# A change to a kernel

A Trainium2 kernel in Tile. Each change is traced through the code before it is run; then its result is given, and at the end why.

## The inputs

From the reference program:

~~~python
D_MODEL = 1024
BATCH = 1
SEQ = 512
DEPTH = 1
CHUNK = 64
EPS = 1e-6
D_MIX = D_MODEL
D_A = D_MIX // 2
A_HEADS = 4
A_HEAD_DIM = D_A // A_HEADS
GMLP_BLOCK = 128
D_B = D_MIX - D_A
B_HEADS = 4
B_KEY_DIM = D_B // B_HEADS
B_VAL_DIM = D_B // B_HEADS
D_BK = B_HEADS * B_KEY_DIM
D_BV = B_HEADS * B_VAL_DIM
D_IN = 2 * D_A + 2 * D_BK + 2 * D_BV
N_GROUPS = 4
EXPERTS_PER_GROUP = 8
N_EXPERTS = N_GROUPS * EXPERTS_PER_GROUP
TOP_K_IN_GROUP = 2
D_EXPERT = D_MODEL // 2
MOE_BLOCK = 256
DEPTH_2 = 2
N_MIXERS = 4
CONV_WIDTH = 3
CONV_DIM = D_MODEL
DIL_WINDOWS = (128, 512, 2048)
DIL_RATES = (1, 4, 16)
DIL_HEADS = 8
DIL_HEAD_DIM = D_MODEL // DIL_HEADS
DIL_DIM = DIL_HEADS * DIL_HEAD_DIM
SWA_HALF = 128
SWA_Q_HEADS = 16
SWA_KV_HEADS = 4
SWA_HEAD_DIM = 64
SWA_DIM = SWA_Q_HEADS * SWA_HEAD_DIM
DIFF_HEADS = 8
DIFF_HEAD_DIM = D_MODEL // (2 * DIFF_HEADS)
DIFF_DIM = DIFF_HEADS * 2 * DIFF_HEAD_DIM
Q_BLOCK = 128
ROPE_THETA = 10000.0
NORM_EPS = 1e-6
SUBLN_EPS = 1e-5
def setup_inputs(seed=0):
    out = dict(first_inputs(seed))
    for name, value in second_inputs(seed + 1).items():
        if name != "x":
            out[name + "_2"] = value
    return out
def setup_inputs(seed=0):
    import zlib
    import numpy as np
    out = dict(_drawn_inputs(seed))
    spreads = {}
    factors = {'gmlp_v_gain': 2.936,
     'hgrn_lower_bounds': 4.022,
     'b_group_router': 6.424,
     'b_expert_router': 3.454,
     'norm_g_2': 5.666,
     'final_g_2': 2.822}
    for name, (base, spread) in spreads.items():
        noise = np.random.default_rng([zlib.crc32(name.encode()), seed]).standard_normal(out[name].shape)
        drawn = base * np.exp(spread * noise) if base else spread * noise
        out[name] = __import__('jax').numpy.asarray(drawn.astype(out[name].dtype))
    for name, factor in factors.items():
        out[name] = (out[name] * factor).astype(out[name].dtype)
    return out
~~~

## The kernel

This version passes the check below. Parts that the changes do not touch are left out, as marked.

~~~python
from collections import deque
from functools import partial
from contextlib import ExitStack
import concourse.bass as bass
import concourse.tile as tile
from concourse import mybir
from concourse._compat import with_exitstack
F32 = mybir.dt.float32
F32R = mybir.dt.float32r
BF = mybir.dt.bfloat16
I32 = mybir.dt.int32
AF = mybir.ActivationFunctionType
OP = mybir.AluOpType
AX = mybir.AxisListType
PSUM = bass.MemoryType.PSUM
S, D = 512, 1024
KT = D // 128
NT = S // 128
NE, NG, EPG = 32, 4, 8
CAP = 64
NEXTRA = 8
NPAIR = NE // 2
HEADS = 8
EPS = 1e-6
BIG = 1.0e6
NEG = -1.0e30
SLOTS = 21
@with_exitstack
def kernel_body(
# ... lines 30 to 32 left out
    w_out, norm2_gain, w_group_router, b_group_router, w_expert_router, b_expert_router,
    w_gate, w_up, w_down, final_gain, c_2, norm_g_2, w_mod_2, b_mod_2, conv_w_in_2, conv_k_2,
    conv_w_out_2, dil_w_in_2, dil_w_out_2, final_g_2, rope_cos, rope_sin, out,
    dbg=None,
):
    nc = tc.nc
    V, A, P, T = nc.vector, nc.scalar, nc.gpsimd, nc.tensor
    dbg = dbg or {}
    cp = ctx.enter_context(tc.tile_pool(name="const", bufs=1))
    wp = ctx.enter_context(tc.tile_pool(name="big", bufs=SLOTS))
    sp = ctx.enter_context(tc.tile_pool(name="small", bufs=2))
    pp = ctx.enter_context(tc.tile_pool(name="psum", bufs=8, space=PSUM))
    ctx.enter_context(tc.manual_schedule())
    live = [0]
    def W(shape, dt=F32, name="w"):
        live[0] += 1
        return wp.tile(shape, dt, tag="w", name=name)
    def free(*ts):
        live[0] -= len(ts)
    def bank(shape=(128, 512), name="ps"):
        return pp.tile(list(shape), F32, tag="b", name=name)
    def mm(o, l, r, start, stop):
        T.matmul(o, l, r, start=start, stop=stop)
    specs = []
    loaded, parts, wlive = {}, {}, [0]
    at = {"load": 0, "split": 0, "taken": 0, "reserve": 2, "ahead": 2, "depth": 2, "most": SLOTS}
    def want(src, shape, cut=True):
        specs.append((src, shape, cut))
        return len(specs) - 1
    def emit_load():
        j = at["load"]
        src, shape, _ = specs[j]
        loaded[j] = W(shape, name="ld")
        wlive[0] += 0 if specs[j][2] else 1
        nc.sync.dma_start(loaded[j], src)
        at["load"] = j + 1
    def emit_split(cuts=1):
        j = at["split"]
        while at["load"] <= j:
            emit_load()
        _, shape, cut = specs[j]
        at["split"] = j + 1
        if cut:
            raw = loaded.pop(j)
            hi = W(shape, F32R, name="hi")
            lo = W(shape, F32R, name="lo")
            parts[j] = (hi, lo)
            n = shape[1] // cuts
            for a in range(cuts):
                r = slice(a * n, (a + 1) * n)
                A.activation(hi[:, r], raw[:, r], AF.Copy)
                V.tensor_tensor(lo[:, r], raw[:, r], hi[:, r].bitcast(F32), op=OP.subtract)
                if a == cuts - 1:
                    free(raw)
                yield
    def pump():
        while (at["load"] < len(specs) and at["load"] - at["split"] < at["depth"]
               and live[0] < SLOTS - at["reserve"] and wlive[0] < at["most"]):
            emit_load()
    def presplit():
        j = at["split"]
        if j < at["load"] and j < at["taken"] + at["ahead"] and live[0] < SLOTS - 1 and specs[j][2]:
            for _ in emit_split():
                pass
    def get(j):
        while at["split"] <= j:
            for _ in emit_split():
                pass
        at["taken"] = j + 1
        return parts.pop(j) if specs[j][2] else loaded.pop(j)
    side, back = deque(), deque()
    def step(queue):
        while queue:
            try:
                next(queue[0])
                return
            except StopIteration:
                queue.popleft()
    def drain(queue=side):
        while queue:
            step(queue)
    def feat_spec(src, c0):
        return want(src[:, c0:c0 + 256].rearrange("(k p) f -> p k f", p=128), [128, 8, 256])
    def tok_spec(src, c0, order=(0, 1)):
        return [want(src[a * 512:(a + 1) * 512, c0:c0 + 512].rearrange("(k p) f -> p k f", p=128),
                     [128, 4, 512]) for a in order]
    xr = x[0].rearrange("(t p) d -> p t d", p=128)
    h = cp.tile([128, NT, D], F32, name="h")
# ... lines 121 to 129 left out
    for t in range(NT):
        nc.sync.dma_start(h[:, t, :], xr[:, t, :])
        if t == 0:
            nc.sync.dma_start(g1[:, 0, :], norm1_gain[0:1, :].to_broadcast([128, D]))
            emit_load()
    ident = cp.tile([128, 128], F32, name="ident")
    ones = cp.tile([128, 128], F32, name="ones")
    jp = cp.tile([128, 128], F32, name="jp")
    P.iota(jp, pattern=[[1, 128]], base=0, channel_multiplier=-1, allow_small_or_imprecise_dtypes=True)
    V.tensor_scalar(ident, jp, 0.0, None, op0=OP.is_equal)
    mhalf = cp.tile([128, 8], F32, name="mhalf")
    V.memset(mhalf, -0.5)
    def rstd(out, ss, n, eps, w):
        P.tensor_scalar(out, ss, 1.0 / n, eps, op0=OP.mult, op1=OP.add)
        P.tensor_tensor(out, out, mhalf[:, :w], op=OP.pow)
    class Split:
        def __init__(self):
            self.t = {}
        def quad(self, a):
            if a not in self.t:
                self.t[a] = [W([128, 4, 512], F32R, name=n) for n in ("ah", "al")]
            return self.t[a]
        def __getitem__(self, k):
            hi, lo = self.quad(k // 4)
            return hi[:, k % 4, :], lo[:, k % 4, :]
        def free(self):
            for t in self.t.values():
                free(*t)
    def sumsq(t, src, out, junk):
        if t % 4 == 2:
            V.scalar_tensor_tensor(junk[:, 1, :], src, 1.0, src, op0=OP.mult, op1=OP.mult, accum_out=out)
        else:
            A.activation(junk[:, 0, :], src, AF.Square, accum_out=out)
    def turn_split(dst, half, t, src):
        pt = bank()
        c = slice(t * 128, (t + 1) * 128)
        for k in range(4):
            T.transpose(pt[:, k * 128:(k + 1) * 128], src[:, k * 128:(k + 1) * 128], ident)
        p3 = pt.rearrange("p (k s) -> p k s", k=4)
        hi, lo = dst.quad(half)
        A.activation(hi[:, :, c], p3, AF.Copy)
        V.tensor_tensor(lo[:, :, c], p3, hi[:, :, c].bitcast(F32), op=OP.subtract)
    LB, NB2, BS, NGC, BM, CK, CC = 0, 8, 16, 20, 36, 84, 108
    NROW = 116
    rows = cp.tile([NROW, 128], F32, name="rows")
    cols = cp.tile([128, NROW], F32, name="cols")
    ph = ExitStack()
    hp_ = ph.enter_context(tc.tile_pool(name="phase1", bufs=1))
    smask = hp_.tile([128, 512], F32, name="smask")
    cm_f = hp_.tile([128, 128], F32, name="cm_f")
    cmask = hp_.tile([128, 128], I32, name="cmask")
    sv = hp_.tile([128, 4, 2, 4], F32, name="sv")
    so = hp_.tile([128, 4, 4, 2], F32, name="so")
    dec = hp_.tile([128, 4, 8], F32, name="dec")
    lbt = hp_.tile([128, 6, 4], F32, name="lbt")
    lb, oml = lbt[:, 0, :], lbt[:, 1, :]
    RUN = 6
    def run_group(ps, terms, first=True, last=True):
        terms = list(terms)
        for n, (l, r) in enumerate(terms):
            mm(ps, l, r, first and n == 0, last and n == len(terms) - 1)
            if n % RUN == RUN - 1:
                yield
    def passes(pairs):
        for lh, ll, rh, rl in pairs:
            yield lh, rh
            yield lh, rl
            yield ll, rh
    def feat_job(j, act, evac, m0):
        hi, lo = get(j)
        for m in range(2):
            ps = bank()
            c = slice(m * 128, (m + 1) * 128)
            yield from run_group(ps, passes(
                (hi[:, k, c], lo[:, k, c], *act[k]) for k in range(KT)))
            evac(m0 + m, ps)
        free(hi, lo)
    def half_pass(ps, w, act, t, a, first, last):
        c = slice(t * 128, (t + 1) * 128)
        return run_group(ps, passes(
            (act[4 * a + k][0][:, c], act[4 * a + k][1][:, c], w[0][:, k, :], w[1][:, k, :])
            for k in range(4)), first, last)
    def tok_job(js, act, evac, order=(0, 1)):
        ps = {}
        for n, a in enumerate(order):
            w = get(js[n])
            for t in range(NT):
                if n == 0:
                    ps[t] = bank()
                yield from half_pass(ps[t], w, act, t, a, n == 0, n == 1)
                if n == 1:
                    evac(t, ps[t])
            free(*w)
    def tile_job(js, act, evac, order=(0, 1)):
        wts = [get(j) for j in js]
        for t in range(NT):
            ps = bank()
            for n, a in enumerate(order):
                yield from half_pass(ps, wts[n], act, t, a, n == 0, n == 1)
            evac(t, ps)
        free(*[b for w in wts for b in w])
    def drive(gen, every=2, back_every=2):
        n = 0
        for _ in gen:
            n += 1
            pump()
            presplit()
            if n % every == 0:
                step(side)
            if n % back_every == 0:
                step(back)
    mods = {}
    def mod_task(l, eng):
        acc = W([128, 2, D], name="acc")
        m = cp.tile([128, 24], F32, name=f"mod{l}")
        wms = deque()
        todo = [(part, n) for part in range(3) for n in range(4)]
        def load(part, n):
            wm = W([128, 2, D], name="wm")
            eng.dma_start(wm, w_mod_2[l, n * 256:(n + 1) * 256, part * D:(part + 1) * D]
                          .rearrange("(k p) f -> p k f", p=128))
            wms.append(wm)
        load(*todo[0])
        for i, (part, n) in enumerate(todo):
            if i + 1 < len(todo):
                load(*todo[i + 1])
            yield
            wm = wms.popleft()
            dst = acc[:, part % 2, :]
            for k in range(2):
                s = cs[:, 2 * n + k:2 * n + k + 1]
                if n + k == 0:
                    V.tensor_scalar(dst, wm[:, k, :], s, None, op0=OP.mult)
                else:
                    V.scalar_tensor_tensor(dst, wm[:, k, :], s, dst, op0=OP.mult, op1=OP.add)
                yield
            free(wm)
            if n == 3:
                for _ in range(3):
                    yield
                pc = bank()
                for j in range(8):
                    mm(pc[:, j:j + 1], dst[:, j * 128:(j + 1) * 128], ones[:, 0:1], True, True)
                b = BM + 24 * l + 8 * part
                V.tensor_tensor(m[:, 8 * part:8 * part + 8], pc[:, :8], cols[:, b:b + 8], op=OP.add)
                yield
        V.scalar_tensor_tensor(m[:, 8:16], m[:, 8:16], 1.0, cols[:, NGC + 8 * l:NGC + 8 * l + 8],
                               op0=OP.add, op1=OP.mult)
        mods[l] = (m[:, 0:8], m[:, 8:16], m[:, 16:24])
        free(acc)
        yield
    def gate_rows(l, gb):
        for a in range(2):
            pt = bank()
            for k in range(4):
                T.transpose(pt[:, k * 128:(k + 1) * 128], mods[l][2][:, 4 * a + k:4 * a + k + 1].to_broadcast([128, 128]), ident)
            A.activation(gb[:, a * 512:(a + 1) * 512], pt, AF.Copy)
    cs = cp.tile([128, 8], F32, name="cs")
    xs = [W([128, 2, D], name="xs") for _ in range(2)]
    junk = W([128, 2, D], name="junk")
    ss1 = cp.tile([128, 8], F32, name="ss1")
    nT = Split()
    def norm1(t):
        x_t = xs[t // 2][:, t % 2, :]
        sumsq(t, h[:, t, :], ss1[:, t:t + 1], junk)
        rstd(ss1[:, 4 + t:5 + t], ss1[:, t:t + 1], D, EPS, 1)
        V.scalar_tensor_tensor(x_t, h[:, t, :], ss1[:, 4 + t:5 + t], g1[:, 0, :], op0=OP.mult, op1=OP.mult)
    def turn1(t):
        for half in range(2):
            turn_split(nT, half, t, xs[t // 2][:, t % 2, half * 512:(half + 1) * 512])
    for pos, n, ap in (
            [(LB, 8, hgrn_lower_bounds.rearrange("l (r c) -> (l r) c", c=128)),
# ... lines 302 to 305 left out
            + [(CK, 24, conv_k_2[0].rearrange("j (r c) -> (j r) c", c=128)),
               (CC, 8, c_2[0].rearrange("(r c) -> r c", c=128))]):
        nc.sync.dma_start(rows[pos:pos + n, :], ap)
    rowg = W([128, 4, 512], name="rowg")
    ws = rowg[:, 2, :].rearrange("p (g j) -> p g j", g=4)
    wsT = rowg[:, 3, :].rearrange("p (g j) -> p g j", g=4)
    nc.sync.dma_start(rowg[:, 0, :], gmlp_v_gain[0:1, :].to_broadcast([128, 512]))
    nc.sync.dma_start(rowg[:, 1, :], hgrn_out_gain[0:1, :].to_broadcast([128, 512]))
    nc.sync.dma_start(ws, gmlp_w_s[0].rearrange("g i j -> i g j"))
    pump()
    norm1(0)
    turn1(0)
    norm1(1)
    for _ in emit_split(2):
        pass
    turn1(1)
    at["ahead"] = 0
    def start():
        for t in range(2, NT):
# ... lines 325 to 337 left out
        V.tensor_scalar(cm_f, jp, 0.0, None, op0=OP.is_ge)
# ... lines 339 to 358 left out
    IV = W([128, 4, 512], name="iv")
    def ev_i(t, ps):
        A.activation(IV[:, t, :], ps, AF.Copy)
    drive(tok_job(j_i, nT, ev_i), every=1)
    drain()
    free(*xs, junk, g1)
    HA, HB = {}, {}
    HO = W([128, 4, 512], name="ho")
    def ev_f(m, ps):
        F, K = HA[m // 2][:, m % 2, :], HA[m // 2][:, 2 + m % 2, :]
        A.activation(F, ps, AF.Sigmoid)
        V.tensor_scalar(F, F, oml[:, m:m + 1], lb[:, m:m + 1], op0=OP.mult, op1=OP.add)
        V.tensor_scalar(K, F, -1.0, 1.0, op0=OP.mult, op1=OP.add)
    def ev_q(m, ps):
        Q = HB[m // 2][:, m % 2, :]
        A.activation(Q, ps, AF.Sigmoid)
        V.tensor_tensor(Q, ps, Q, op=OP.mult)
    def ch(ap):
        return ap.rearrange("p (c s) -> p c s", s=64)
    hgrn_done = []
    def hgrn(a):
# ... lines 380 to 401 left out
        for _ in range(8):
# ... lines 403 to 405 left out
        SC, KDT = ([hd[:, i + l, :] for l in range(2)] for i in (0, 2))
        ST = W([128, 2, 8, 128], name="st")
# ... lines 408 to 439 left out
        for l in range(2):
# ... lines 441 to 455 left out
            sq = sp.tile([128, 512], F32, name="sq", tag="sq")
# ... lines 457 to 469 left out
    GV = W([128, 4, 512], name="gv")
    def ev_v(t, ps):
        gv = GV[:, t, :]
        A.activation(gv, ps, AF.Gelu)
        sq = sp.tile([128, 512], F32, name="sq", tag="sq")
        A.activation(sq, gv, AF.Square)
        V.tensor_reduce(sv[:, t, 0, :], sq.rearrange("p (g e) -> p g e", e=128), axis=AX.X, op=OP.add)
        rstd(sv[:, t, 1, :], sv[:, t, 0, :], 128, EPS, 4)
        g3 = gv.rearrange("p (g e) -> p g e", e=128)
        V.tensor_tensor(g3, g3, sv[:, t, 1, :, None].to_broadcast([128, 4, 128]), op=OP.mult)
        V.tensor_tensor(gv, gv, rowg[:, 0, :], op=OP.mult)
    drive(tok_job(j_v, nT, ev_v), every=1)
    MX = W([128, 4, 512], name="mx")
    def gmlp_mix():
        for n in range(4):
            pm = bank()
            for g in range(4):
                c = slice(g * 128, (g + 1) * 128)
                mm(pm[:, c], wsT[:, g, :], GV[:, n, c], True, True)
            V.tensor_tensor(MX[:, n, :].rearrange("p (g e) -> p g e", e=128),
                            pm.rearrange("p (g e) -> p g e", e=128),
                            cols[:, BS:BS + 4, None].to_broadcast([128, 4, 128]), op=OP.add)
            yield
        free(GV)
    side.append(gmlp_mix())
    cT = Split()
    def ev_g(t, ps):
        while len(hgrn_done) < 2:
            step(side)
        sg = sp.tile([128, 512], F32, name="sg", tag="sg")
        A.activation(sg, ps, AF.Sigmoid)
        V.tensor_tensor(sg, sg, ps, op=OP.mult)
        V.tensor_tensor(sg, sg, rowg[:, 1, :], op=OP.mult)
        V.tensor_tensor(HO[:, t, :], HO[:, t, :], sg, op=OP.mult)
    drive(tok_job(j_g, nT, ev_g))
    free(IV)
    def cat_b():
        yield
        yield
        for t in range(NT):
            turn_split(cT, 1, t, HO[:, t, :])
            yield
        free(HO)
    side.append(cat_b())
    def cat_a(t):
        yield
        turn_split(cT, 0, t, MX[:, t, :])
        yield
    def ev_u(t, ps):
        gu = sp.tile([128, 512], F32, name="gu", tag="sg")
        A.activation(gu, ps, AF.Gelu)
        V.tensor_tensor(MX[:, t, :], MX[:, t, :], gu, op=OP.mult)
        side.append(cat_a(t))
    drive(tok_job(j_u, nT, ev_u), every=1)
# ... lines 524 to 536 left out
    def moe_get(j):
        at["split"] = at["taken"] = j + 1
        while at["load"] <= j:
            emit_load()
        return loaded.pop(j)
    ph.close()
    ph = ExitStack()
    rp = ph.enter_context(tc.tile_pool(name="phase2", bufs=1))
    def small(shape, name, dt=F32):
        return rp.tile(shape, dt, name=name)
# ... lines 547 to 549 left out
    P.iota(io32, pattern=[[0, NT], [1, NE]], base=0, channel_multiplier=0, allow_small_or_imprecise_dtypes=True)
# ... lines 551 to 553 left out
    P.iota(io256, pattern=[[1, 256]], base=0, channel_multiplier=0, allow_small_or_imprecise_dtypes=True)
    pcol = small([128, NPAIR + NEXTRA], "pcol", F32)
    P.iota(pcol, pattern=[[128, NPAIR + NEXTRA]], base=0, channel_multiplier=1, allow_small_or_imprecise_dtypes=True)
# ... lines 557 to 559 left out
    V.tensor_scalar(tri_b, jp, 0.0, None, op0=OP.is_gt)
# ... lines 561 to 566 left out
    hH = [W([128, 2, D], F32R, name="hH") for _ in range(2)]
    hL = [W([128, 2, D], F32R, name="hL") for _ in range(2)]
    ss2 = small([128, 3, NT], "ss2")
    lg = small([128, NT, NG + NE], "lg")
    def route_half(t, a):
        c = slice(a * 512, (a + 1) * 512)
        sq = sp.tile([128, 512], F32, name="sq", tag="sq")
        A.activation(sq, h[:, t, c], AF.Square, accum_out=ss2[:, a, t:t + 1])
        pt = bank()
        for k in range(4):
            T.transpose(pt[:, k * 128:(k + 1) * 128], h[:, t, (4 * a + k) * 128:(4 * a + k + 1) * 128], ident)
        nr = sp.tile([128, 4, 128], F32, name="nr", tag="sg")
# ... lines 579 to 594 left out
    def split_in(t):
        r = ss2[:, 2, t:t + 1]
        H = hH[t // 2][:, t % 2, :]
        A.activation(H, h[:, t, :], AF.Copy, scale=r)
        V.scalar_tensor_tensor(hL[t // 2][:, t % 2, :], h[:, t, :], r, H.bitcast(F32), op0=OP.mult, op1=OP.subtract)
    def ev_o(a):
        def ev(t, ps):
            c = slice(a * 512, (a + 1) * 512)
            V.tensor_tensor(h[:, t, c], h[:, t, c], ps, op=OP.add)
            side.append(route_half(t, a))
        return ev
    at["depth"], at["reserve"], at["most"] = 30, 4, 8
    drive(tok_job(j_o[0], cT, ev_o(0), (1, 0)), every=1)
# ... lines 608 to 610 left out
    drive(tile_job(j_o[1], cT, ev_o(1), (1, 0)), every=1)
# ... lines 612 to 616 left out
    drain()
    def bc(ap, shape):
        return ap.to_broadcast(shape)
    gl = lg[:, :, 0:NG]
# ... lines 621 to 624 left out
    ga, gb = small([128, NT, NG], "ga"), small([128, NT, NG], "gb")
    ea, eb = small([128, NT, NE], "ea"), small([128, NT, NE], "eb")
    on1 = [small([128, NT, NE], f"on{c}") for c in range(2)]
    mb = small([128, NT, NE], "mb", BF)
    def first_max(src, n, io, m, idx, oh, tmp):
        V.tensor_reduce(m, src, axis=AX.X, op=OP.max)
        V.tensor_tensor(tmp, src, bc(m[:, :, None], [128, NT, n]), op=OP.is_equal)
        V.scalar_tensor_tensor(tmp, tmp, -100.0, io, op0=OP.mult, op1=OP.add)
        V.tensor_reduce(idx, tmp, axis=AX.X, op=OP.min)
        V.tensor_tensor(oh, io100, bc(idx[:, :, None], [128, NT, n]), op=OP.is_equal) if n == NE else \
            V.tensor_tensor(oh, io100[:, :, :NG], bc(idx[:, :, None], [128, NT, n]), op=OP.is_equal)
# ... lines 636 to 646 left out
    V.tensor_tensor(mb, on1[0], on1[1], op=OP.add)
# ... lines 648 to 663 left out
    V.tensor_tensor(sl, sl, rk, op=OP.add)
    V.tensor_scalar(ov, rk, float(CAP), BIG, op0=OP.is_ge, op1=OP.mult)
    V.tensor_tensor(sl, sl, ov, op=OP.add)
    V.tensor_reduce(gs, gb, axis=AX.X, op=OP.add)
    V.tensor_tensor(tq, mx[:, 1, :], mx[:, 0, :], op=OP.subtract)
    A.activation(w2, tq, AF.Exp)
    V.tensor_scalar(w1, w2, 1.0, None, op0=OP.add)
    V.tensor_tensor(w1, w1, gs, op=OP.mult)
    V.reciprocal(w1, w1)
    V.tensor_tensor(w2, w2, w1, op=OP.mult)
    RW = W([128, 4, 512], name="RW")
    def rows_of(n, src):
        pt = bank()
        for t in range(NT):
            T.transpose(pt[:, t * 128:(t + 1) * 128], bc(src[:, t:t + 1], [128, 128]), ident)
        if n % 2:
            A.activation(RW[:, n, :], pt, AF.Copy)
        else:
            V.tensor_copy(RW[:, n, :], pt)
    for n, src in enumerate((sl[:, 0, :], sl[:, 1, :], w1, w2)):
        rows_of(n, src)
    at["reserve"], at["most"] = 0, 12
    pump()
    XT, OT, OHT = {}, {}, {}
    wsl = small([128, 2, NPAIR + NEXTRA], "wsl")
    s256 = small([128, 2, NT], "s256")
    def gather(q, codes=None):
        V.tensor_scalar(s256, sl if codes is None else codes, -256.0 * q, None, op0=OP.add)
        og = W([128, 2, NT, 256], F32R, name="og")
        ohr = og[:, 0]
        for t in range(NT):
            V.tensor_scalar(og[:, 1, t, :], io256, s256[:, 0, t:t + 1], None, op0=OP.is_equal)
            V.scalar_tensor_tensor(ohr[:, t, :], io256, s256[:, 1, t:t + 1], og[:, 1, t, :].bitcast(F32),
                                   op0=OP.is_equal, op1=OP.add)
        XT[q] = W([128, KT, 256], name="XT")
        for k in range(KT):
            px = bank()
            n = 0
            for t in range(NT):
                for src in (hH, hL):
                    mm(px[:, :256], src[t // 2][:, t % 2, k * 128:(k + 1) * 128], ohr[:, t, :], n == 0, n == 7)
                    n += 1
            A.activation(XT[q][:, k, :], px[:, :256], AF.Copy, scale=n2c[:, k:k + 1])
        free(og)
    def two_half(ps, lhs, ws, n):
        for k in range(n):
            for e in range(2):
                mm(ps[64 * e:64 * e + 64], lhs(e, k), ws[e, k // 4][:, k % 4, :], k == 0, k == n - 1)
    def pair(p, fetch, between, last=False, drop=False):
        X = XT[p // 2]
        off = (p % 2) * 128
        ms = W([128, 4, 512], name="ms")
        sil, ht = ms[:, 0, :], ms[:, 1, :]
        tmp = sp.tile([128, 512], F32, name="tmp", tag="sq")
        oht = sp.tile([128, 512], F32R, name="oht", tag="sg")
        pc = pcol[:, p:p + 1]
        V.tensor_scalar(tmp, RW[:, 0, :], pc, None, op0=OP.is_equal)
        V.scalar_tensor_tensor(oht, RW[:, 1, :], pc, tmp, op0=OP.is_equal, op1=OP.add)
        for c in range(2):
            V.scalar_tensor_tensor(tmp, RW[:, c, :], pc, RW[:, 2 + c, :], op0=OP.is_equal, op1=OP.mult,
                                   accum_out=wsl[:, c, p:p + 1])
        V.tensor_tensor(wsl[:, 0, p:p + 1], wsl[:, 0, p:p + 1], wsl[:, 1, p:p + 1], op=OP.add)
        def wfree(ws):
            wlive[0] -= len(ws)
            free(*ws.values())
            ws.clear()
            pump()
        pg, pu = bank(), bank()
        for n, ps in enumerate((pg, pu)):
            for a in range(2):
                ws = {(e, 0): fetch(n, e, a) for e in range(2)}
                for k in range(4):
                    for e in range(2):
                        mm(ps[64 * e:64 * e + 64], X[:, 4 * a + k, off + 64 * e:off + 64 * e + 64],
                           ws[e, 0][:, k, :], a + k == 0, 4 * a + k == 7)
                wfree(ws)
        if drop:
            free(X)
        A.activation(sil, pg, AF.Silu)
        V.tensor_tensor(sil, sil, pu, op=OP.mult)
        between()
        pt = bank()
        for k in range(4):
            T.transpose(pt[:, k * 128:(k + 1) * 128], sil[:, k * 128:(k + 1) * 128], ident)
        A.activation(ht, pt, AF.Copy)
        free(ms)
        O = W([128, 2, D], F32R, name="O")
        OT[p] = (O[:, 0, :], O[:, 1, :], O)
        OHT[p] = oht
        for a in range(2):
            po = bank()
            c = slice(a * 512, (a + 1) * 512)
            ws = {(e, 0): fetch(2, e, a) for e in range(2)}
            two_half(po, lambda e, k: ht[:, k * 128 + 64 * e:k * 128 + 64 * e + 64], ws, 4)
            wfree(ws)
            A.activation(OT[p][0][:, c], po, AF.Copy, scale=wsl[:, 0, p:p + 1])
            V.scalar_tensor_tensor(OT[p][1][:, c], po, wsl[:, 0, p:p + 1], O[:, 0, c].bitcast(F32),
                                   op0=OP.mult, op1=OP.subtract)
            if last:
                combine(p, (a,))
    def combine(p, halves=(0, 1)):
        for t in range(NT):
            for a in halves:
                c = slice(a * 512, (a + 1) * 512)
                pb = bank()
                for n in range(2):
                    mm(pb, OHT[p][:, t * 128:(t + 1) * 128], OT[p][n][:, c], n == 0, n == 1)
                V.tensor_tensor(h[:, t, c], h[:, t, c], pb, op=OP.add)
        if halves[-1] == 1:
            free(OT[p][2])
    def static(p):
        return lambda n, e, a: moe_get(jd[2 * p + e, a] if n == 2 else (jg, ju)[n][2 * p + e, a])
    xb, xe = small([128, 4, NE], "xb"), small([1, 16, NE], "xe")
    xi, xj = small([1, 17], "xi", I32), small([1, 16], "xj")
    xbas = small([128, 2, NT], "xbas")
    def count_more():
        V.tensor_scalar(xb[:, 0, :], cnt, float(CAP), None, op0=OP.is_gt)
        for n in range(2, S // CAP):
            V.scalar_tensor_tensor(xb[:, 0, :], cnt, float(CAP * n), xb[:, 0, :], op0=OP.is_gt, op1=OP.add)
        V.tensor_tensor_scan(xb[:, 1, :], ones[:, :NE], xb[:, 0, :], 0.0, op0=OP.mult, op1=OP.add)
        V.tensor_tensor(xb[:, 2, :], xb[:, 1, :], xb[:, 0, :], op=OP.subtract)
        V.tensor_tensor(xe, xb[0:1, 1:2, :].to_broadcast([1, 16, NE]), io256[0:1, 0:16, None].to_broadcast([1, 16, NE]),
                        op=OP.is_le)
        V.tensor_reduce(xj, xe, axis=AX.X, op=OP.add)
        V.tensor_scalar(xi[:, 0:16], xj, float(NE - 1), None, op0=OP.min)
        V.tensor_copy(xi[:, 16:17], xb[0:1, 1, NE - 1:NE])
        return nc.values_load(xi[0:1, 16:17], min_val=0, max_val=16)
    def dynamic(j):
        ex = [nc.sync.value_load(xi[0:1, 2 * j + e:2 * j + e + 1], min_val=0, max_val=NE - 1) for e in range(2)]
        def fetch(n, e, a):
            t = W([128, 4, 512], name="wx")
            wlive[0] += 1
            src = (w_gate, w_up, w_down)[n][0, bass.ds(ex[e], 1)]
            src = src[:, :, a * 512:(a + 1) * 512] if n == 2 else src[:, a * 512:(a + 1) * 512, :]
            nc.sync.dma_start(t, src.rearrange("o (k q) f -> q (o k) f", q=128))
            return t
        return fetch
    def more_codes():
        for c in range(2):
            V.tensor_tensor(eb, on1[c], xb[:, 2:3, :].to_broadcast([128, NT, NE]), op=OP.mult)
            V.tensor_reduce(xbas[:, c, :], eb, axis=AX.X, op=OP.add)
        V.tensor_scalar(xbas, xbas, float(CAP), CAP * (NE - 1.0), op0=OP.mult, op1=OP.add)
        V.tensor_tensor(xbas, xbas, rk, op=OP.add)
        V.tensor_scalar(ov, rk, float(CAP), -BIG, op0=OP.is_lt, op1=OP.mult)
        V.tensor_tensor(xbas, xbas, ov, op=OP.add)
        for c in range(2):
            rows_of(c, xbas[:, c, :])
    def more(j):
        gather(NPAIR // 2 + j // 2, xbas)
        pair(NPAIR + j, dynamic(j), lambda: None, True, True)
    gather(0)
    n_more = None
    for p in range(NPAIR):
        def between():
            if p:
                combine(p - 1)
            if p % 2 and p < NPAIR - 1:
                gather(p // 2 + 1)
        pair(p, static(p), between, p == NPAIR - 1, p % 2)
        at["most"] = 10
        if p == 0:
            n_more = count_more()
    at["most"] = 0
    with tc.If(n_more > 0):
        more_codes()
        more(0)
    with tc.If(n_more > 2):
        for j in range(1, NEXTRA):
            with tc.If(n_more > 2 * j):
                more(j)
    at["most"] = 10
    free(*hL, *hH, RW)
    ph.close()
    ph = ctx.enter_context(ExitStack())
    rp = ph.enter_context(tc.tile_pool(name="phase3", bufs=1))
    if "h2" in dbg:
        nc.sync.dma_start(dbg["h2"].rearrange("(t p) d -> p t d", p=128), h)
    def load_row(src):
        t = W([128, 2, D], name="row")
        nc.scalar.dma_start(t[:, 0, :], src.to_broadcast([128, D]))
        return t
    ci = conv_w_in_2[0]
    j_c = [[feat_spec(ci, g * D + 256 * j) for g in (1, 2, 0, 3)] for j in range(4)]
    j_co = [tok_spec(conv_w_out_2[0], 512 * a) for a in range(2)]
    di = dil_w_in_2[0]
    j_d = [[feat_spec(di, g * D + 256 * hp) for g in (3, 4, 5, 0, 1, 2, 6, 7)] for hp in range(4)]
    j_do = [tok_spec(dil_w_out_2[0], 512 * a) for a in range(2)]
    def norm_part(t, xs2, junk, ss, fg=None):
        c = h[:, t, :]
        if fg is not None:
            sumsq(t, c, ss[:, 0, t:t + 1], junk)
            rstd(ss[:, 1, t:t + 1], ss[:, 0, t:t + 1], D, EPS, 1)
            V.scalar_tensor_tensor(c, c, ss[:, 1, t:t + 1], fg[:, 0, :], op0=OP.mult, op1=OP.mult)
        sumsq(t + 1, c, ss[:, 2, t:t + 1], junk)
        rstd(ss[:, 3, t:t + 1], ss[:, 2, t:t + 1], D, EPS, 1)
        V.tensor_scalar(xs2[t // 2][:, t % 2, :], c, ss[:, 3, t:t + 1], None, op0=OP.mult)
    def norm_evac(l, banks, dst, order=False):
        sh, sc, _ = mods[l]
        for k in range(KT):
            val = sp.tile([128, 512], F32, name="sq", tag="sq")
            src, out_ = banks[k], val
            if order:
                src = src.rearrange("p (i c) -> p c i", c=4)
                out_ = val.rearrange("p (c i) -> p c i", c=4)
            hi, lo = dst[k]
            A.activation(out_, src, AF.Identity, bias=sh[:, k:k + 1], scale=sc[:, k:k + 1])
            if k % 2:
                A.activation(hi, val, AF.Copy)
            else:
                V.tensor_copy(hi, val)
            V.tensor_tensor(lo, val, hi.bitcast(F32), op=OP.subtract)
    def transposes(t, xs2, banks, ks):
        for k in ks:
            T.transpose(banks[k][:, t * 128:(t + 1) * 128], xs2[t // 2][:, t % 2, k * 128:(k + 1) * 128], ident)
    at.update(ahead=2, depth=2, reserve=2, most=SLOTS)
    pump()
    fg = load_row(final_gain[None, :])
    xs = [W([128, 2, D], name="xs") for _ in range(2)]
    junk = W([128, 2, D], name="junk")
    ssx = rp.tile([128, 4, NT], F32, name="ssx")
    banks = [bank(name="tb") for _ in range(KT)]
    for t in range(NT):
        norm_part(t, xs, junk, ssx, fg)
        transposes(t, xs, banks, range(KT))
    if "x2" in dbg:
        nc.sync.dma_start(dbg["x2"].rearrange("(t p) d -> p t d", p=128), h)
    free(*xs, junk, fg)
    hT = Split()
    norm_evac(0, banks, hT)
    yT = Split()
    back.append(mod_task(1, P))
    consts2 = {}
    def mask_task():
        rope = rp.tile([128, 4, 512], F32, name="rope")
        nc.scalar.dma_start(rope[:, 0, :], rope_cos)
        nc.scalar.dma_start(rope[:, 1, :], rope_sin)
        msk = rope[:, 2:4, :].bitcast(BF).rearrange("p a (b f) -> p (a b) f", b=2)
        for c in range(4):
            md = sp.tile([128, 512], F32, name="md", tag="sg")
            P.iota(md.rearrange("p (c j) -> p c j", c=4), pattern=[[-1, 4], [-4, 128]], base=c,
                   channel_multiplier=4, allow_small_or_imprecise_dtypes=True)
            V.tensor_tensor(md, md, md, op=OP.mult)
            V.tensor_scalar(msk[:, c, :], md, 4096.0, NEG, op0=OP.is_gt, op1=OP.mult)
            yield
        m2k = rp.tile([128, 256], F32, name="m2k")
        V.tensor_tensor(m2k[:, 0:128], jp, jp, op=OP.mult)
        V.tensor_scalar(m2k[:, 0:128], m2k[:, 0:128], 4096.0, NEG, op0=OP.is_gt, op1=OP.mult)
        md = sp.tile([128, 512], F32, name="md", tag="sg")
        mi = md[:, 0:128].bitcast(I32)
        V.tensor_scalar(mi, jp, 0.25, None, op0=OP.mult)
# ... lines 914 to 917 left out
        yield
    back.append(mask_task())
    CV = {}
    def ev_conv(j, g):
        def ev(m, ps):
# ... lines 923 to 927 left out
            if g == 0:
                A.activation(cv, ps, AF.Copy)
            elif g == 1:
                V.tensor_tensor(t, ps, cv, op=OP.mult)
                V.tensor_scalar(cv, t, ck[1], None, op0=OP.mult)
                V.scalar_tensor_tensor(cv[:, 1:], t[:, :511], ck[0], cv[:, 1:], op0=OP.mult, op1=OP.add)
                V.scalar_tensor_tensor(cv[:, :511], t[:, 1:], ck[2], cv[:, :511], op0=OP.mult, op1=OP.add)
            elif g == 2:
                V.tensor_tensor(cv, ps, cv, op=OP.mult)
            else:
                A.activation(t, ps, AF.Silu)
                V.tensor_tensor(cv, cv, t, op=OP.mult)
                hi, lo = yT[k]
                A.activation(hi, cv, AF.Copy)
                V.tensor_tensor(lo, cv, hi.bitcast(F32), op=OP.subtract)
                if m == 1:
                    free(CV[j])
        return ev
    for j in range(4):
        for g in range(4):
            drive(feat_job(j_c[j][g], hT, ev_conv(j, g), 0), every=2)
    drain()
    hT.free()
    def gated(l, gb):
        gate_rows(l, gb)
        def add(t, a, ps):
            c = slice(a * 512, (a + 1) * 512)
            tm = sp.tile([128, 512], F32, name="sg", tag="sg")
            V.tensor_tensor(tm, ps, gb[:, c], op=OP.mult)
            V.tensor_tensor(h[:, t, c], h[:, t, c], tm, op=OP.add)
        return add
    xs = [W([128, 2, D], name="xs") for _ in range(2)]
    junk = W([128, 2, D], name="junk")
    gb0 = W([128, 2, D], name="gb")
    add0 = gated(0, gb0[:, 0, :])
    def ev_co(a, t, ps):
        add0(t, a, ps)
        if a == 1:
            norm_part(t, xs, junk, ssx)
    for a in range(2):
        drive(tile_job(j_co[a], yT, partial(ev_co, a)))
    yT.free()
    free(gb0)
    if "conv" in dbg:
        nc.sync.dma_start(dbg["conv"].rearrange("(t p) d -> p t d", p=128), h)
    banks = [bank(name="tb") for _ in range(KT)]
    for t in range(NT):
        transposes(t, xs, banks, range(KT))
    free(*xs, junk)
    hT = Split()
    norm_evac(1, banks, hT, True)
    rope, msk, m2k = consts2["m"]
    yT = Split()
    QK, ZV = {}, {}
    SCALE = 128.0 ** -0.5
    def ev_rope(hp, g, kq):
        def ev(m, ps):
            dst = QK[hp, g][:, 2 * kq + m, :]
            sw = sp.tile([128, 512], F32, name="sq", tag="sq")
            A.activation(sw[0:64], ps[64:128], AF.Copy)
            A.activation(sw[64:128], ps[0:64], AF.Copy)
            V.tensor_tensor(dst, ps, rope[:, 0, :], op=OP.mult)
            P.tensor_tensor(sw, sw, rope[:, 1, :], op=OP.mult)
            V.tensor_tensor(dst, dst, sw, op=OP.add)
        return ev
    def v_job(hp):
        hi, lo = get(j_d[hp][6])
        v = ZV[hp][:, 2:4, :].rearrange("p a (b f) -> p (a b) f", b=2)
        for t in range(NT):
            ps = bank()
            c = slice(t * 128, (t + 1) * 128)
            yield from run_group(ps[:, :256], passes(
                (hT[k][0][:, c], hT[k][1][:, c], hi[:, k, :], lo[:, k, :])
                for k in range(KT)))
            A.activation(v[:, t, :], ps[:, :256], AF.Copy)
        free(hi, lo)
    def ev_z(hp):
        def ev(m, ps):
            A.activation(ZV[hp][:, m, :], ps, AF.Silu)
        return ev
    st8 = rp.tile([128, 2, 8], F32, name="st8")
    def attend(hp, m):
# ... lines 1010 to 1012 left out
        v = ZV[hp][:, 2:4, :].rearrange("p a (b f) -> p (a b) f", b=2)[:, :, m * 128:(m + 1) * 128]
        at_ = W([128, 2, 1024], name="at")
        pT = W([128, 4, 512], name="pT")
        def score(c):
            cs_ = slice(c * 128, (c + 1) * 128)
            s1, s2 = bank(), bank()
            mm(s1, q[0][:, cs_], k_[0], True, True)
            for g in (1, 2):
                mm(s2[:, (g - 1) * 128:g * 128], q[g][:, cs_], k_[g][:, cs_], True, True)
# ... lines 1022 to 1031 left out
        def turn(c):
            pt = bank()
            for j in range(4):
                T.transpose(pt[:, j * 128:(j + 1) * 128], at_[:, c % 2, j * 128:(j + 1) * 128], ident)
            A.activation(pT[:, :, c * 128:(c + 1) * 128], pt.rearrange("p (j s) -> p j s", j=4), AF.Copy)
# ... lines 1037 to 1049 left out
        y = sp.tile([128, 512], F32, name="sq", tag="sq")
        V.tensor_tensor(y.rearrange("p (i c) -> p c i", c=4), po.rearrange("p (c i) -> p c i", c=4),
                        ZV[hp][:, m, :].rearrange("p (c i) -> p c i", c=4), op=OP.mult)
        hi, lo = yT[kk]
        A.activation(hi, y, AF.Copy)
        V.tensor_tensor(lo, y, hi.bitcast(F32), op=OP.subtract)
# ... lines 1056 to 1066 left out
        drive(v_job(hp), every=2)
        drive(feat_job(j_d[hp][7], hT, ev_z(hp), 0), every=2)
# ... lines 1069 to 1074 left out
    junk = W([128, 2, D], name="junk")
    ot = [W([128, 2, D], name="ot") for _ in range(2)]
    ssf = rp.tile([128, 2, NT], F32, name="ssf")
    outr = out[0].rearrange("(t p) d -> p t d", p=128)
    def ev_do(a, t, ps):
        add1(t, a, ps)
        if a == 1:
            c = h[:, t, :]
            sumsq(t, c, ssf[:, 0, t:t + 1], junk)
            rstd(ssf[:, 1, t:t + 1], ssf[:, 0, t:t + 1], D, EPS, 1)
            V.scalar_tensor_tensor(ot[t // 2][:, t % 2, :], c, ssf[:, 1, t:t + 1], fg2[:, 0, :],
                                   op0=OP.mult, op1=OP.mult)
            nc.sync.dma_start(outr[:, t, :], ot[t // 2][:, t % 2, :])
# ... lines 1088 to 1091 left out
_INS = ['x', 'norm1_gain', 'w_in', 'gmlp_v_gain', 'gmlp_w_s', 'gmlp_b_s', 'hgrn_lower_bounds',
# ... lines 1093 to 1096 left out
def _rope_tables():
    import numpy as np
    inv = np.float32(10000.0) ** (-np.arange(0, 128, 2, dtype=np.float32) / np.float32(128))
    ang = np.arange(S, dtype=np.float32)[:, None] * inv[None, :].astype(np.float32)
    order = np.arange(S).reshape(128, 4).T.reshape(-1)
    c, s = np.cos(ang)[order].T, np.sin(ang)[order].T
    return (np.ascontiguousarray(np.concatenate([c, c], 0), np.float32),
            np.ascontiguousarray(np.concatenate([-s, s], 0), np.float32))
def kernel(**inputs):
# ... lines 1106 to 1113 left out
    for name, a in given.items():
        arrays[f"in_{name}_dram"] = a
        args.append(nc.dram_tensor(f"in_{name}_dram", a.shape, mybir.dt.from_np(a.dtype),
                                   kind="ExternalInput").ap())
    args.append(nc.dram_tensor("out_0_dram", (1, S, D), F32, kind="ExternalOutput").ap())
# ... lines 1119 to 1123 left out
~~~

## The check

Each version is built for the chip and then run in the instruction-level simulator with its race detector on. The run must end, and the outputs must be finite and agree with the reference within bounds. A version can fail by a data race, a semaphore race, a deadlock, NaN or inf, wrong values, a read of memory that it has not written, or a refusal by the build. The simulator fills memory that was never written with NaN and refuses most reads of bytes that still belong to an earlier tile. Tile gives a tile its slot at its first write; tiles of one tag take their slots in the order in which the code first writes them, while other ready work may be reordered; a deadlock over slots is found when the kernel is built. The race detector takes semaphore waits and drains, with what follows from them, as order. Queue order serves between TensorE's matmuls and transposes, except in the row-tile case below; on another engine it does not order a compute instruction's write after an earlier compute instruction's read, whatever the distance. It also counts as data races, when nothing orders them, two engines on one PSUM bank and 32-partition quadrant, reads included; two matmuls from different row tiles of one tiling mode into one bank and quadrant; and two Pool instructions in which different Q7 cores both read or both write the same 16 partitions, the cores being counted from each operand's start partition. A wait on an engine's compute instruction covers its earlier compute instructions. Most reads of SBUF or PSUM bytes last written under another tensor's name are refused, padding included.

## Change 1, to the kernel above

~~~diff
--- before.py
+++ after.py
@@ -44,11 +44,15 @@
     pp = ctx.enter_context(tc.tile_pool(name="psum", bufs=8, space=PSUM))
     ctx.enter_context(tc.manual_schedule())
     live = [0]
+    fixed = {}
     def W(shape, dt=F32, name="w"):
+        if name in fixed:
+            return fixed[name]
         live[0] += 1
         return wp.tile(shape, dt, tag="w", name=name)
     def free(*ts):
-        live[0] -= len(ts)
+        if not fixed:
+            live[0] -= len(ts)
     def bank(shape=(128, 512), name="ps"):
         return pp.tile(list(shape), F32, tag="b", name=name)
     def mm(o, l, r, start, stop):
@@ -160,15 +164,19 @@
             V.scalar_tensor_tensor(junk[:, 1, :], src, 1.0, src, op0=OP.mult, op1=OP.mult, accum_out=out)
         else:
             A.activation(junk[:, 0, :], src, AF.Square, accum_out=out)
-    def turn_split(dst, half, t, src):
+    def turn_split(dst, half, t, src, order=False):
         pt = bank()
-        c = slice(t * 128, (t + 1) * 128)
         for k in range(4):
             T.transpose(pt[:, k * 128:(k + 1) * 128], src[:, k * 128:(k + 1) * 128], ident)
-        p3 = pt.rearrange("p (k s) -> p k s", k=4)
         hi, lo = dst.quad(half)
-        A.activation(hi[:, :, c], p3, AF.Copy)
-        V.tensor_tensor(lo[:, :, c], p3, hi[:, :, c].bitcast(F32), op=OP.subtract)
+        if order:
+            p3 = pt.rearrange("p (k i c) -> p k c i", k=4, c=4)
+            hi, lo = (a.rearrange("p k (c i) -> p k c i", c=4)[:, :, :, 32 * t:32 * t + 32] for a in (hi, lo))
+        else:
+            p3 = pt.rearrange("p (k s) -> p k s", k=4)
+            hi, lo = (a[:, :, t * 128:(t + 1) * 128] for a in (hi, lo))
+        A.activation(hi, p3, AF.Copy)
+        V.tensor_tensor(lo, p3, hi.bitcast(F32), op=OP.subtract)
     LB, NB2, BS, NGC, BM, CK, CC = 0, 8, 16, 20, 36, 84, 108
     NROW = 116
     rows = cp.tile([NROW, 128], F32, name="rows")
@@ -278,12 +286,16 @@
         mods[l] = (m[:, 0:8], m[:, 8:16], m[:, 16:24])
         free(acc)
         yield
-    def gate_rows(l, gb):
+    def bc_row(vec, dst):
         for a in range(2):
             pt = bank()
             for k in range(4):
-                T.transpose(pt[:, k * 128:(k + 1) * 128], mods[l][2][:, 4 * a + k:4 * a + k + 1].to_broadcast([128, 128]), ident)
-            A.activation(gb[:, a * 512:(a + 1) * 512], pt, AF.Copy)
+                T.transpose(pt[:, k * 128:(k + 1) * 128], vec[:, 4 * a + k:4 * a + k + 1].to_broadcast([128, 128]), ident)
+            A.activation(dst[:, a * 512:(a + 1) * 512], pt, AF.Copy)
+    def load_row(src):
+        t = W([128, 2, D], name="row")
+        nc.scalar.dma_start(t[:, 0, :], src.to_broadcast([128, D]))
+        return t
     cs = cp.tile([128, 8], F32, name="cs")
     xs = [W([128, 2, D], name="xs") for _ in range(2)]
     junk = W([128, 2, D], name="junk")
@@ -724,10 +736,10 @@
                                    accum_out=wsl[:, c, p:p + 1])
         V.tensor_tensor(wsl[:, 0, p:p + 1], wsl[:, 0, p:p + 1], wsl[:, 1, p:p + 1], op=OP.add)
         def wfree(ws):
-            wlive[0] -= len(ws)
-            free(*ws.values())
-            ws.clear()
-            pump()
+            if p < NPAIR:
+                wlive[0] -= len(ws)
+                free(*ws.values())
+                pump()
         pg, pu = bank(), bank()
         for n, ps in enumerate((pg, pu)):
             for a in range(2):
@@ -787,18 +799,6 @@
         V.tensor_reduce(xj, xe, axis=AX.X, op=OP.add)
         V.tensor_scalar(xi[:, 0:16], xj, float(NE - 1), None, op0=OP.min)
         V.tensor_copy(xi[:, 16:17], xb[0:1, 1, NE - 1:NE])
-        return nc.values_load(xi[0:1, 16:17], min_val=0, max_val=16)
-    def dynamic(j):
-        ex = [nc.sync.value_load(xi[0:1, 2 * j + e:2 * j + e + 1], min_val=0, max_val=NE - 1) for e in range(2)]
-        def fetch(n, e, a):
-            t = W([128, 4, 512], name="wx")
-            wlive[0] += 1
-            src = (w_gate, w_up, w_down)[n][0, bass.ds(ex[e], 1)]
-            src = src[:, :, a * 512:(a + 1) * 512] if n == 2 else src[:, a * 512:(a + 1) * 512, :]
-            nc.sync.dma_start(t, src.rearrange("o (k q) f -> q (o k) f", q=128))
-            return t
-        return fetch
-    def more_codes():
         for c in range(2):
             V.tensor_tensor(eb, on1[c], xb[:, 2:3, :].to_broadcast([128, NT, NE]), op=OP.mult)
             V.tensor_reduce(xbas[:, c, :], eb, axis=AX.X, op=OP.add)
@@ -806,8 +806,17 @@
         V.tensor_tensor(xbas, xbas, rk, op=OP.add)
         V.tensor_scalar(ov, rk, float(CAP), -BIG, op0=OP.is_lt, op1=OP.mult)
         V.tensor_tensor(xbas, xbas, ov, op=OP.add)
-        for c in range(2):
-            rows_of(c, xbas[:, c, :])
+        return nc.values_load(xi[0:1, 16:17], min_val=0, max_val=16)
+    def dynamic(j):
+        ex = [nc.sync.value_load(xi[0:1, 2 * j + e:2 * j + e + 1], min_val=0, max_val=NE - 1) for e in range(2)]
+        def fetch(n, e, a):
+            t = bufs[0]
+            bufs.rotate(-1)
+            src = (w_gate, w_up, w_down)[n][0, bass.ds(ex[e], 1)]
+            src = src[:, :, a * 512:(a + 1) * 512] if n == 2 else src[:, a * 512:(a + 1) * 512, :]
+            nc.sync.dma_start(t, src.rearrange("o (k q) f -> q (o k) f", q=128))
+            return t
+        return fetch
     def more(j):
         gather(NPAIR // 2 + j // 2, xbas)
         pair(NPAIR + j, dynamic(j), lambda: None, True, True)
@@ -823,73 +832,81 @@
         at["most"] = 10
         if p == 0:
             n_more = count_more()
+        elif p == NPAIR - 4:
+            at["most"] = 8
+        elif p == NPAIR - 3:
+            at["most"] = 8
+            fg = load_row(final_gain[None, :])
+            mrow = W([128, 2, D], name="mrow")
+            for n in range(2):
+                bc_row(mods[0][1 - n], mrow[:, n, :])
+        elif p > NPAIR - 3:
+            at["most"] = 8
     at["most"] = 0
+    bufs = deque(W([128, 4, 512], name="wx") for _ in range(8))
+    more_tiles = {"og": W([128, 2, NT, 256], F32R, name="og"), "XT": W([128, KT, 256], name="XT"),
+                  "ms": W([128, 4, 512], name="ms"), "O": W([128, 2, D], F32R, name="O")}
+    for t in [*bufs, *more_tiles.values()]:
+        A.activation(t[(slice(0, 1),) + (0,) * (len(t.shape) - 2) + (slice(0, 1),)], mhalf[0:1, 0:1], AF.Copy)
+    fixed.update(more_tiles)
     with tc.If(n_more > 0):
-        more_codes()
+        for c in range(2):
+            rows_of(c, xbas[:, c, :])
         more(0)
     with tc.If(n_more > 2):
         for j in range(1, NEXTRA):
-            with tc.If(n_more > 2 * j):
-                more(j)
+            more(j)
     at["most"] = 10
-    free(*hL, *hH, RW)
+    fixed.clear()
+    free(*bufs, *more_tiles, *hL, *hH, RW)
     ph.close()
     ph = ctx.enter_context(ExitStack())
     rp = ph.enter_context(tc.tile_pool(name="phase3", bufs=1))
     if "h2" in dbg:
         nc.sync.dma_start(dbg["h2"].rearrange("(t p) d -> p t d", p=128), h)
-    def load_row(src):
-        t = W([128, 2, D], name="row")
-        nc.scalar.dma_start(t[:, 0, :], src.to_broadcast([128, D]))
-        return t
     ci = conv_w_in_2[0]
     j_c = [[feat_spec(ci, g * D + 256 * j) for g in (1, 2, 0, 3)] for j in range(4)]
     j_co = [tok_spec(conv_w_out_2[0], 512 * a) for a in range(2)]
     di = dil_w_in_2[0]
     j_d = [[feat_spec(di, g * D + 256 * hp) for g in (3, 4, 5, 0, 1, 2, 6, 7)] for hp in range(4)]
     j_do = [tok_spec(dil_w_out_2[0], 512 * a) for a in range(2)]
-    def norm_part(t, xs2, junk, ss, fg=None):
+    def norm_in(t, x_t, ss, mrow, fg=None, xg=None):
         c = h[:, t, :]
+        s = ss[:, t, :]
+        sq = sp.tile([128, 2, 512], BF, name="sq", tag="sq").rearrange("p a b -> p (a b)")
+        A.activation(sq, c, AF.Square, accum_out=s[:, 0:1])
+        src = c
+        r = s[:, 2:3]
+        rstd(r, s[:, 0:1], D, EPS, 1)
         if fg is not None:
-            sumsq(t, c, ss[:, 0, t:t + 1], junk)
-            rstd(ss[:, 1, t:t + 1], ss[:, 0, t:t + 1], D, EPS, 1)
-            V.scalar_tensor_tensor(c, c, ss[:, 1, t:t + 1], fg[:, 0, :], op0=OP.mult, op1=OP.mult)
-        sumsq(t + 1, c, ss[:, 2, t:t + 1], junk)
-        rstd(ss[:, 3, t:t + 1], ss[:, 2, t:t + 1], D, EPS, 1)
-        V.tensor_scalar(xs2[t // 2][:, t % 2, :], c, ss[:, 3, t:t + 1], None, op0=OP.mult)
-    def norm_evac(l, banks, dst, order=False):
-        sh, sc, _ = mods[l]
-        for k in range(KT):
-            val = sp.tile([128, 512], F32, name="sq", tag="sq")
-            src, out_ = banks[k], val
-            if order:
-                src = src.rearrange("p (i c) -> p c i", c=4)
-                out_ = val.rearrange("p (c i) -> p c i", c=4)
-            hi, lo = dst[k]
-            A.activation(out_, src, AF.Identity, bias=sh[:, k:k + 1], scale=sc[:, k:k + 1])
-            if k % 2:
-                A.activation(hi, val, AF.Copy)
-            else:
-                V.tensor_copy(hi, val)
-            V.tensor_tensor(lo, val, hi.bitcast(F32), op=OP.subtract)
-    def transposes(t, xs2, banks, ks):
-        for k in ks:
-            T.transpose(banks[k][:, t * 128:(t + 1) * 128], xs2[t // 2][:, t % 2, k * 128:(k + 1) * 128], ident)
+            (P if t % 2 else V).tensor_tensor(xg, c, fg[:, 0, :], op=OP.mult)
+            sq = sp.tile([128, 2, 512], BF, name="sq", tag="sq").rearrange("p a b -> p (a b)")
+            A.activation(sq, xg, AF.Square, accum_out=s[:, 1:2])
+            P.tensor_tensor(s[:, 3:4], r, r, op=OP.mult)
+            P.tensor_tensor(s[:, 1:2], s[:, 1:2], s[:, 3:4], op=OP.mult)
+            rstd(s[:, 3:4], s[:, 1:2], D, EPS, 1)
+            P.tensor_tensor(s[:, 3:4], s[:, 3:4], r, op=OP.mult)
+            A.activation(c, xg, AF.Copy, scale=r)
+            src, r = xg, s[:, 3:4]
+        V.scalar_tensor_tensor(x_t, src, r, mrow[:, 0, :], op0=OP.mult, op1=OP.mult)
+        V.tensor_tensor(x_t, x_t, mrow[:, 1, :], op=OP.add)
     at.update(ahead=2, depth=2, reserve=2, most=SLOTS)
     pump()
-    fg = load_row(final_gain[None, :])
     xs = [W([128, 2, D], name="xs") for _ in range(2)]
-    junk = W([128, 2, D], name="junk")
-    ssx = rp.tile([128, 4, NT], F32, name="ssx")
-    banks = [bank(name="tb") for _ in range(KT)]
+    xg = [W([128, 2, D], name="xg") for _ in range(2)]
+    ssx = rp.tile([128, NT, 4], F32, name="ssx")
+    hT = Split()
+    def turn_in(t, order=False):
+        for half in range(2):
+            turn_split(hT, half, t, xs[t // 2][:, t % 2, half * 512:(half + 1) * 512], order)
     for t in range(NT):
-        norm_part(t, xs, junk, ssx, fg)
-        transposes(t, xs, banks, range(KT))
+        norm_in(t, xs[t // 2][:, t % 2, :], ssx, mrow, fg, xg[t // 2][:, t % 2, :])
+        if t:
+            turn_in(t - 1)
+    turn_in(NT - 1)
     if "x2" in dbg:
         nc.sync.dma_start(dbg["x2"].rearrange("(t p) d -> p t d", p=128), h)
-    free(*xs, junk, fg)
-    hT = Split()
-    norm_evac(0, banks, hT)
+    free(*xs, *xg, fg, mrow)
     yT = Split()
     back.append(mod_task(1, P))
     consts2 = {}
@@ -949,7 +966,7 @@
     drain()
     hT.free()
     def gated(l, gb):
-        gate_rows(l, gb)
+        bc_row(mods[l][2], gb)
         def add(t, a, ps):
             c = slice(a * 512, (a + 1) * 512)
             tm = sp.tile([128, 512], F32, name="sg", tag="sg")
@@ -957,25 +974,28 @@
             V.tensor_tensor(h[:, t, c], h[:, t, c], tm, op=OP.add)
         return add
     xs = [W([128, 2, D], name="xs") for _ in range(2)]
-    junk = W([128, 2, D], name="junk")
     gb0 = W([128, 2, D], name="gb")
+    mrow = W([128, 2, D], name="mrow")
     add0 = gated(0, gb0[:, 0, :])
+    for n in range(2):
+        bc_row(mods[1][1 - n], mrow[:, n, :])
+    hT = Split()
+    def turn_late(t):
+        yield
+        turn_in(t, True)
+        yield
     def ev_co(a, t, ps):
         add0(t, a, ps)
         if a == 1:
-            norm_part(t, xs, junk, ssx)
+            norm_in(t, xs[t // 2][:, t % 2, :], ssx, mrow)
+            side.append(turn_late(t))
     for a in range(2):
-        drive(tile_job(j_co[a], yT, partial(ev_co, a)))
+        drive(tile_job(j_co[a], yT, partial(ev_co, a)), every=1)
     yT.free()
-    free(gb0)
+    drain()
+    free(gb0, mrow, *xs)
     if "conv" in dbg:
         nc.sync.dma_start(dbg["conv"].rearrange("(t p) d -> p t d", p=128), h)
-    banks = [bank(name="tb") for _ in range(KT)]
-    for t in range(NT):
-        transposes(t, xs, banks, range(KT))
-    free(*xs, junk)
-    hT = Split()
-    norm_evac(1, banks, hT, True)
     rope, msk, m2k = consts2["m"]
     yT = Split()
     QK, ZV = {}, {}
~~~

### Trace

1. The hunks in order.
- `fixed`: `W` returns a stored tile by name. `free` counts only while `fixed` is empty.
- `turn_split`: gains `order`, with views of one PSUM bank and of the `hi`/`lo` quads.
- `gate_rows` becomes `bc_row(vec, dst)`. `load_row` moves up.
- `wfree` acts only for `p < NPAIR`.
- The `more_codes` arithmetic joins `count_more` and runs after pair 0. `dynamic` rotates over `bufs`.
- MoE tail: `most` 8, early `fg` and `mrow`, eight `wx` tiles plus og, XT, ms, O, each touched by ScalarE. The inner Ifs are dropped.
- Phase 3: `norm_in`, `turn_in`, `mrow`, `xg`, ssx `[128, NT, 4]`; `norm_evac` and the held banks are gone.
- Conv output: `mrow` from `mods[1]`, `turn_late` on `side`, `every=1`.

2. Early codes. `count_more` now writes `xbas`, `eb` and `ov` after pair 0. Do pairs 1 to 15 read or rewrite them? `gather(q)` without codes reads `sl`, and `pair` reads RW, pcol and wsl. `on1`, `rk` and `xb[:, 2:3, :]` are complete by then. RW rows 0 and 1 are replaced only inside the first If, after pair 15. The values survive.

3. Unguarded extra pairs. With `n_more` = 3, `j` = 1 is needed and `j` = 2..7 are not. For those, `xi` is capped at `NE - 1`, so `value_load` stays in range. No code equals `pcol[:, 16 + j]`: codes end before it, and tokens without overflow sit near -1e6. The one-hots are 0, X is 0, silu(0)·0 is 0, `wsl` is 0, and `h` gains 0. The last column is 23 of 24. With `n_more` = 1 or 2 the first If covers both experts. Values are kept.

4. Fixed tiles. `gather` asks for og and XT, `pair` for ms and O, and all four names are in `more_tiles`. Each is 8 KiB per partition: og is 2·4·256·4 bytes, XT is 8·256·4. X is filled for k = 0..7 before `pair` reads it. ms row 0 is written by Silu and row 1 by `A.activation(ht, pt, AF.Copy)` before its reads; each half of O is written before the `combine` that reads it. The touch index for og is `(0:1, 0, 0, 0:1)`, giving [1, 1], and its source `mhalf` was memset.

5. `bufs`. A pair makes 4 + 4 + 4 = 12 fetches over 8 tiles. Fetch 8 rewrites tile 0, last read by the gate matmuls. Access tracking is on the tile, so that DMA waits for those matmuls; they need nothing from the later DMA. At most two fetched tiles are in use together. `wfree` leaves `ws` uncleared, but each loop rebinds it.

6. Slots in the tail. After pair 15: hH, hL and RW are 5; fg and mrow 2; bufs 8; the fixed four; total 19 of 21. No spec follows the MoE weights until phase 3. Pair 14 peaks at 5 + XT + ms + O(13) + 8 weights + 2 = 18. The closing `free` takes 8 + 4 + 4 + 1 = 17, leaving 2; iterating the dictionary gives four keys and only the length counts. `fixed.clear()` comes first, so the subtraction happens.

7. Is `mods[0]` ready after pair 13? The old code read it in `norm_evac(0, ...)`, and from the MoE loop to there nothing steps `back` or `side`. So it was set before the loop. `m` is in the const pool. `bc_row(mods[0][1 - n], mrow[:, n, :])` puts scale in row 0 and shift in row 1, and the transpose of a broadcast column gives `dst[:, 128k + j] = vec[j, k]`.

8. `norm_in` arithmetic. xg = c·g, r = rstd(c); the second sum is Σxg²·r², which is Σy² for y = xg·r. Then `s3` = rstd(y)·r, and x = xg·s3·scale + shift. `h` becomes xg·r. This is the old formula. The write of `c` by ScalarE follows the reads of `c` by a tracked dependence. Pool operands all start at partition 0 and touch no PSUM. `sq` is bf16 [128, 1024], 2 KiB, equal to the tag's size, and never read; the sum goes to fp32 `s`, and the Trainium skill says the accumulator adds fp32 results.

9. `order` layout. Local token 4i + c of tile t was put at c·128 + (32t + i). Now `"p (k i c) -> p k c i"` meets `(c i)` sliced `32 * t:32 * t + 32`. For t = 2, i = 5, c = 3: token 277, old place 3·128 + 69 = 453, new place the same. The PSUM view has steps 128, 1, 4 over 4, 4, 32: three free dims. Per the Trainium skill's scalar-operand page, tensor_tensor takes three 3-D patterns, and per its SBUF page partitions are counted apart. It has one PSUM tensor input, and the writes go to SBUF.

10. Is `mods[1]` ready before the conv-output drive? Each conv `feat_job` yields 4 times per m, 8 in all, so `back` is stepped 4 times; 16 jobs give 64. `mod_task` yields 12·3 + 3·4 + 1 = 49, with `mods[l]` set before the 49th. `mask_task` takes five more. 54 ≤ 64, so both are done (part of `mask_task` is left out, but its yields are printed).

11. Slots in the conv-output drive, where hT now overlaps yT. Before it: yT 4, xs 2, gb, mrow = 8. The a = 0 drive ends with wts 4, split parts 4, raw loads 2. In a = 1: after `get` live is 14; yield 1 splits d0 (15); yield 2 loads d2 and splits d1 (17); yield 3 loads d3 (18). Each t has 4 yields, so live is 18 when `ev_co` runs for t = 0. `turn_late(0)` then calls `quad` twice: 22, above 21. Does the build deadlock?

12. Slots are taken at first write, not at `W`. At `turn_in(0)` `xs[1]` is unwritten. Held: yT 4, xs[0], gb, mrow, wts 4, parts 4, loads 2, hT 4 = 21. It just fits. The next first write is `xs[1]` in `norm_in(2)`. `turn_late(1)` is appended at the end of t = 1; during t = 2 the four side steps reach its `turn_in` at step 2, the last read of `xs[0]`. Only after the fourth does `norm_in(2)` come. So xs[0] is released by earlier instructions and xs[1] takes its slot. `pump` stops at live ≥ 19 and `presplit` at ≥ 20, so nothing else enters. No cycle; 21 of 21 are used.

13. `turn_in` resolves `hT` at call time; `hT = Split()` is rebound after the old one's last use and before the first `turn_late`. `drain()` finishes `turn_late(3)` before hT is used. Phase-3 start holds fg, mrow, xs 2, xg 2, hT 4, loads 2 = 12. For the opening loop `turn_in(t - 1)` follows `norm_in(t - 1)`. No removed buffer is read later in the printed lines; junk is allocated anew near the end.

14. Registers: seven pairs of `value_load` now sit in one If, but each pair dies after its 12 fetches. The Trainium skill does not say how many fit; this stays a small open risk, as does the use of `.shape` on a tile.

15. Weighing: no certain fault. The riskiest access is the first write of `xs[1]` with all 21 slots held; it closes because `side.append(turn_late(t))` with `every=1` emits the last read of `xs[0]` first. The forecast is that the version passes.

Verdict before the run: it passes the check (chance of passing: 80 in 100).

### Result

The version passed the check.

## Why change 1 passed

A near version deadlocked:

~~~text
DeadlockException: Deadlock detected!
Tile og_5001 (needed by I-4998, BassTileConditionalBlock from kernel.py::843) is waiting for a slot of tag 'w' of pool 'big' (bufs=21); only 7 of that tag's slots are held (by RW_1893, hH_1412, hH_1413, hL_1414, hL_1415, mrow_2146, row_2144), but this control-flow block can't start until as many are free as its body uses.
If the tiles on a line above must be live at the same time, raise bufs= for their tag or give some of them another tag.
  line 1126, in kernel: with _tile.TileContext(nc) as tc:
~~~

From that version to this one:

~~~diff
--- before.py
+++ after.py
@@ -45,9 +45,13 @@
     ctx.enter_context(tc.manual_schedule())
     live = [0]
+    fixed = {}
     def W(shape, dt=F32, name="w"):
+        if name in fixed:
+            return fixed[name]
         live[0] += 1
         return wp.tile(shape, dt, tag="w", name=name)
     def free(*ts):
-        live[0] -= len(ts)
+        if not fixed:
+            live[0] -= len(ts)
     def bank(shape=(128, 512), name="ps"):
         return pp.tile(list(shape), F32, tag="b", name=name)
@@ -806,5 +810,4 @@
     def dynamic(j):
         ex = [nc.sync.value_load(xi[0:1, 2 * j + e:2 * j + e + 1], min_val=0, max_val=NE - 1) for e in range(2)]
-        bufs = deque(W([128, 4, 512], name="wx") for _ in range(8))
         def fetch(n, e, a):
             t = bufs[0]
@@ -814,10 +817,8 @@
             nc.sync.dma_start(t, src.rearrange("o (k q) f -> q (o k) f", q=128))
             return t
-        return fetch, lambda: free(*bufs)
+        return fetch
     def more(j):
         gather(NPAIR // 2 + j // 2, xbas)
-        fetch, done = dynamic(j)
-        pair(NPAIR + j, fetch, lambda: None, True, True)
-        done()
+        pair(NPAIR + j, dynamic(j), lambda: None, True, True)
     gather(0)
     n_more = None
@@ -832,9 +833,21 @@
         if p == 0:
             n_more = count_more()
+        elif p == NPAIR - 4:
+            at["most"] = 8
+        elif p == NPAIR - 3:
+            at["most"] = 8
             fg = load_row(final_gain[None, :])
             mrow = W([128, 2, D], name="mrow")
-        elif p < 3:
-            bc_row(mods[0][2 - p], mrow[:, p - 1, :])
+            for n in range(2):
+                bc_row(mods[0][1 - n], mrow[:, n, :])
+        elif p > NPAIR - 3:
+            at["most"] = 8
     at["most"] = 0
+    bufs = deque(W([128, 4, 512], name="wx") for _ in range(8))
+    more_tiles = {"og": W([128, 2, NT, 256], F32R, name="og"), "XT": W([128, KT, 256], name="XT"),
+                  "ms": W([128, 4, 512], name="ms"), "O": W([128, 2, D], F32R, name="O")}
+    for t in [*bufs, *more_tiles.values()]:
+        A.activation(t[(slice(0, 1),) + (0,) * (len(t.shape) - 2) + (slice(0, 1),)], mhalf[0:1, 0:1], AF.Copy)
+    fixed.update(more_tiles)
     with tc.If(n_more > 0):
         for c in range(2):
@@ -843,8 +856,8 @@
     with tc.If(n_more > 2):
         for j in range(1, NEXTRA):
-            with tc.If(n_more > 2 * j):
-                more(j)
+            more(j)
     at["most"] = 10
-    free(*hL, *hH, RW)
+    fixed.clear()
+    free(*bufs, *more_tiles, *hL, *hH, RW)
     ph.close()
     ph = ctx.enter_context(ExitStack())
~~~

The place where this could most easily have broken is slot supply at the extra-pair blocks. The near version's message states what stopped it: this control-flow block "can't start until as many are free as its body uses". That body, `with tc.If(n_more > 2):`, drew og, XT, ms, O and eight `bufs` for each of seven values of j. With 7 of 21 slots held, 14 were free. One pair draws 12 tiles in all, never all live at once, and 12 would fit, so likely the block is charged for more than one pair's tiles. The message prints no count.

Here `bufs = deque(...)` and `more_tiles` are created before both Ifs. The `A.activation(t[...], mhalf[0:1, 0:1], AF.Copy)` loop gives each its first write, and so its slot, outside the blocks. `if name in fixed: return fixed[name]` and `t = bufs[0]` make both bodies reuse them, so neither body needs a new slot of tag `w`. Held by then are 5 (hH, hL, RW), 2 (row, mrow), 8 and 4, that is 19 of 21.

Early touching alone would not serve without the `fixed` lookup, since `W` would make new tiles (not run). `free` under `if not fixed` keeps the count true, and the closing `free` brings 19 down to 2.

On a chip. No chip run of this version is shown, and a pass in the simulator leaves that open.

The trace in hindsight. Steps 4 to 6 come nearest to deciding it: they show the names in `more_tiles`, the rotation of `bufs` and 19 of 21 slots. They treat this as a live count and miss that a block needs its slots before it starts, so the change's main purpose goes unexplained.

Step 9 is false: "token 277". With t = 2, i = 5, c = 3 the token is 256 + 23 = 279; place 453 is right.

Step 15 names `xs[1]` riskiest. Its count of 21 recounts correctly, but the near run failed at the Ifs.

Step 6's "No spec follows the MoE weights" and step 7's placing of `mods[0]` rest partly on left-out lines. The pass settles step 14's doubts about registers and `.shape` for the build, and step 11's deadlock question.

To carry over. When a change moves tile allocations into or out of a `tc.If` body, check which tiles get their first write inside it: by the builder's message, the block waits until as many slots are free as its body uses, so a peak-live count alone does not show that it can start.
